# A change to a kernel

A Trainium2 kernel in Tile. Each change is traced through the code before it is run; then its result is given, and at the end why.

## The inputs

From the reference program:

~~~python
D_MODEL = 1024
BATCH = 1
SEQ = 2048
DEPTH = 1
MIX_WIDTH = D_MODEL
SB_WIDTH = D_MODEL // 2
SB_HEADS = 8
SB_HEAD_DIM = SB_WIDTH // SB_HEADS
POOL_WIDTH = MIX_WIDTH - SB_WIDTH
POOL_WINDOWS = (2, 4, 8, 16)
POOL_GROUPS = len(POOL_WINDOWS)
POOL_GROUP_DIM = POOL_WIDTH // POOL_GROUPS
IN_WIDTH = 3 * SB_WIDTH + POOL_WIDTH
D_FF = -(-8 * D_MODEL // (3 * 256)) * 256
Q_BLOCK = 128
N_MOD = 6
EPS = 1e-6
kernel_name = "hybrid_stickbreak_pool_block"
_drawn_inputs = setup_inputs
def setup_inputs(seed: int = 0) -> dict:
    key = jax.random.key(seed)
    ks = jax.random.split(key, 16)
    f32 = jnp.float32
    def nrm(k, shape, fan_in):
        return jax.random.normal(k, shape, f32) * fan_in ** -0.5
    def gain(k):
        return 1.0 + 0.05 * jax.random.normal(k, (DEPTH, D_MODEL), f32)
    return {
        "x": jax.random.normal(ks[0], (BATCH, SEQ, D_MODEL), f32),
        "c": jax.random.normal(ks[1], (BATCH, D_MODEL), f32),
        "w_cond": nrm(ks[2], (DEPTH, D_MODEL, N_MOD * D_MODEL), D_MODEL),
        "b_cond": 0.01 * jax.random.normal(ks[3], (DEPTH, N_MOD * D_MODEL), f32),
        "g_mix_pre": gain(ks[4]),
        "g_mix_post": gain(ks[5]),
        "w_in": nrm(ks[6], (DEPTH, D_MODEL, IN_WIDTH), D_MODEL),
        "w_pool": nrm(ks[7], (DEPTH, POOL_GROUPS, POOL_GROUP_DIM, POOL_GROUP_DIM), POOL_GROUP_DIM),
        "pool_scale": 1.0 + 0.1 * jax.random.normal(ks[8], (DEPTH, POOL_WIDTH), f32),
        "w_out": nrm(ks[9], (DEPTH, MIX_WIDTH, D_MODEL), MIX_WIDTH),
        "g_ffn_pre": gain(ks[10]),
        "g_ffn_post": gain(ks[11]),
        "w_gate": nrm(ks[12], (DEPTH, D_MODEL, D_FF), D_MODEL),
        "w_up": nrm(ks[13], (DEPTH, D_MODEL, D_FF), D_MODEL),
        "w_down": nrm(ks[14], (DEPTH, D_FF, D_MODEL), D_FF),
    }
def setup_inputs(seed=0):
    import zlib
    import numpy as np
    out = dict(_drawn_inputs(seed))
    spreads = {}
    factors = {'b_cond': 3.724}
    for name, (base, spread) in spreads.items():
        noise = np.random.default_rng([zlib.crc32(name.encode()), seed]).standard_normal(out[name].shape)
        drawn = base * np.exp(spread * noise) if base else spread * noise
        out[name] = __import__('jax').numpy.asarray(drawn.astype(out[name].dtype))
    for name, factor in factors.items():
        out[name] = (out[name] * factor).astype(out[name].dtype)
    return out
~~~

## The kernel

This version passes the check below.

~~~python
from contextlib import ExitStack
import concourse.bass as bass
import concourse.tile as tile
from concourse import mybir
from concourse.masks import make_identity
from concourse._compat import with_exitstack
F32 = mybir.dt.float32
F32R = mybir.dt.float32r
AF = mybir.ActivationFunctionType
ALU = mybir.AluOpType
ET = mybir.EngineType
PSUM = bass.MemoryType.PSUM
DRAM = bass.MemoryType.DRAM
P = 128
S = 2048
D = 1024
KC = D // P
HEADS = 8
DH = 64
SBW = 512
NG = 4
DFF = 2816
NF = DFF // P
TB = 512
NTB = S // TB
NT = S // P
EPS = 1e-6
NEG = -1e30
WT = 4
LAG = 2
OFF = 7
@with_exitstack
def block_kernel(ctx, tc, x, c, w_cond, b_cond, g_mix_pre, g_mix_post, w_in, w_pool,
                 pool_scale, w_out, g_ffn_pre, g_ffn_post, w_gate, w_up, w_down, out):
    nc = tc.nc
    CS, WS, WOS = nc.gpsimd, nc.gpsimd, 4
    xf = x[0]
    of = out[0]
    w_cond, w_in, w_out = w_cond[0], w_in[0], w_out[0]
    w_gate, w_up, w_down = w_gate[0], w_up[0], w_down[0]
    w_pool = w_pool[0]
    def raw(ap):
        return ap.bitcast(F32)
    def split(hi, lo, src, low=nc.vector):
        nc.scalar.copy(hi, src)
        low.tensor_tensor(lo, src, raw(hi), ALU.subtract)
    def rows(w):
        return w.rearrange("(kc p) n -> p kc n", p=P)
    def mm3(ps, terms, first=True, last=True):
        n = len(terms)
        for i, ((lh, ll), (rh, rl)) in enumerate(terms):
            nc.tensor.matmul(ps, lh, rh, start=first and i == 0, stop=False)
            nc.tensor.matmul(ps, lh, rl, start=False, stop=False)
            nc.tensor.matmul(ps, ll, rh, start=False, stop=last and i == n - 1)
    def open_pool(stack, name, bufs=1, side=None):
        kw = {"side": side} if side else {}
        return stack.enter_context(tc.tile_pool(name=name, bufs=bufs, reuse_waits="tile", **kw))
    dram = ctx.enter_context(tc.tile_pool(name="dram", bufs=1, space=DRAM))
    const = ctx.enter_context(tc.tile_pool(name="const", bufs=1))
    def dt(name, shape):
        return dram.tile(shape, F32, tag=name, name=name)
    qd = [[dt(f"qd{i}_{tb}", [2, P, TB]) for tb in range(NTB)] for i in range(4)]
    kd = [[dt(f"kd{i}_{tb}", [2, P, TB]) for tb in range(NTB)] for i in range(4)]
    vd = [dt(f"vd{i}", [TB, HEADS, P]) for i in range(NTB)]
    mtd = [dt(f"mtd{i}", [KC, P, TB]) for i in range(NTB)]
    x1d = [dt(f"x1d{i}", [P, D]) for i in range(NT)]
    h2d = [dt(f"h2d{i}", [P, KC, P]) for i in range(NT // 2)]
    f0d = [dt(f"f0d{i}", [P, TB]) for i in range(NT // 2)]
    gmd = dt("gmd", [P, D])
    gfd = dt("gfd", [P, D])
    ident = const.tile([P, P], F32, tag="ident", name="ident")
    make_identity(nc, ident)
    mhalf = const.tile([P, 1], F32, tag="mhalf", name="mhalf")
    nc.vector.memset(mhalf, -0.5)
    mods = {n: const.tile([P, KC], F32, tag=n, name=n) for n in ("am", "bm", "af", "bf")}
    def rstd_of(pool, ss, name):
        v = pool.tile([P, 1], F32, tag="rs_v", bufs=2, name=f"{name}_v")
        nc.vector.tensor_scalar(v, ss, 1.0 / D, EPS, ALU.mult, ALU.add)
        r = pool.tile([P, 1], F32, tag="rs_r", bufs=2, name=f"{name}_r")
        nc.gpsimd.tensor_tensor(r, v, mhalf, ALU.pow)
        return r
    def modulated_t(pool, new_ps, xs, a, b, name):
        for half in range(2):
            pt = new_ps(f"{name}_pt{half}")
            for j in range(4):
                kc = 4 * half + j
                nc.tensor.transpose(pt[:, j * P:(j + 1) * P], xs[:, kc * P:(kc + 1) * P], ident)
            h32 = pool.tile([P, 4, P], F32, tag="h32", bufs=2, name=f"{name}_h{half}")
            for j in range(4):
                kc = 4 * half + j
                if half:
                    nc.scalar.activation(h32[:, j, :], pt[:, j * P:(j + 1) * P], AF.Identity,
                                         bias=b[:, kc:kc + 1], scale=a[:, kc:kc + 1])
                else:
                    nc.vector.tensor_scalar(h32[:, j, :], pt[:, j * P:(j + 1) * P],
                                            a[:, kc:kc + 1], b[:, kc:kc + 1], ALU.mult, ALU.add)
            yield slice(4 * half, 4 * half + 4), h32
    ph1 = ExitStack()
    order = ExitStack()
    order.enter_context(tc.manual_schedule(engines={ET.PE, ET.Activation, ET.DVE, ET.Pool}))
    psp = ph1.enter_context(tc.tile_pool(name="ps1", bufs=2, space=PSUM, reuse_waits="tile"))
    c1 = open_pool(ph1, "c1")
    wst = open_pool(ph1, "wst", bufs=2)
    up = open_pool(ph1, "up")
    def psum(tag, bufs, name):
        return psp.tile([P, TB], F32, tag=tag, bufs=bufs, name=name)
    mm_ps = lambda name: psum("mm", 2, name)
    z_ps = lambda name: psum("z", 2, name)
    t_ps = lambda name: psum("wt", 2, name)
    av_ps = lambda name: psum("av", 2, name)
    ident_r = c1.tile([P, P], F32R, tag="ident_r", name="ident_r")
    nc.vector.tensor_copy(ident_r, ident)
    ones = c1.tile([P, P], F32, tag="ones", name="ones")
    nc.vector.memset(ones, 1.0)
    neg32 = c1.tile([P, P], F32, tag="neg32", name="neg32")
    nc.gpsimd.memset(neg32, 0.0)
    nc.gpsimd.affine_select(out=neg32, in_=neg32, compare_op=ALU.is_gt, fill=NEG, base=0,
                            pattern=[[-1, P]], channel_multiplier=1)
    neg_r = c1.tile([P, P], F32R, tag="neg_r", name="neg_r")
    nc.vector.tensor_copy(neg_r, neg32)
    rcnt = c1.tile([P, 16], F32, tag="rcnt", name="rcnt")
    for j in range(16):
        nc.gpsimd.memset(rcnt[:, j:j + 1], 1.0 / (j + 1))
    colv = c1.tile([P, 68], F32, tag="colv", name="colv")
    cs = c1.tile([P, KC], F32, tag="cs", name="cs")
    wp = [(c1.tile([P, P], F32R, tag=f"wph{g}", name=f"wph{g}"),
           c1.tile([P, P], F32R, tag=f"wpl{g}", name=f"wpl{g}")) for g in range(NG)]
    halo = [c1.tile([P, 16], F32, tag=f"halo{g}", name=f"halo{g}") for g in range(NG)]
    hts = ExitStack()
    ha = open_pool(hts, "ha", side="right")
    hb = open_pool(hts, "hb", side="right")
    pro = ExitStack()
    hc = open_pool(pro, "hc", side="right")
    tokp = open_pool(pro, "tok", bufs=2, side="right")
    condst = ExitStack()
    cond = open_pool(condst, "cond", bufs=2, side="right")
    ht = {}
    c_sb = cond.tile([P, KC], F32, tag="c", bufs=1, name="c_sb")
    nc.sync.dma_start(c_sb, c[0].rearrange("(p kc) -> p kc", p=P))
    vrows = cond.tile([P, P], F32, tag="vrows", bufs=1, name="vrows")
    nc.sync.dma_start(vrows[0:48, :], b_cond[0].rearrange("(r q) -> r q", q=P))
    nc.sync.dma_start(vrows[48:56, :], g_mix_pre[0].rearrange("(r q) -> r q", q=P))
    nc.sync.dma_start(vrows[56:64, :], g_ffn_pre[0].rearrange("(r q) -> r q", q=P))
    nc.sync.dma_start(vrows[64:68, :], pool_scale[0].rearrange("(r q) -> r q", q=P))
    nc.scalar.activation(cs, c_sb, AF.Sigmoid)
    nc.vector.tensor_tensor(cs, cs, c_sb, ALU.mult)
    tv = t_ps("tv")
    nc.tensor.transpose(tv[:, 0:68], vrows[0:68, :], ident[0:68, 0:68])
    nc.vector.tensor_copy(colv, tv[:, 0:68])
    wc_rows = w_cond.rearrange("(p kc) n -> p kc n", p=P)
    def cond_step(acc, part, kc):
        wc = cond.tile([P, D], F32, tag="wc", bufs=4, name=f"wc{part}_{kc}")
        nc.sync.dma_start(wc, wc_rows[:, kc, part * D:(part + 1) * D])
        if kc == 0:
            nc.vector.tensor_scalar_mul(acc, wc, cs[:, 0:1])
        elif part > 1 and kc % 2:
            nc.scalar.mul(wc, wc, cs[:, kc:kc + 1])
            nc.gpsimd.tensor_tensor(acc, acc, wc, ALU.add)
        else:
            nc.vector.scalar_tensor_tensor(acc, wc, cs[:, kc:kc + 1], acc, ALU.mult, ALU.add)
    def new_acc(part):
        return cond.tile([P, D], F32, tag="acc", bufs=2, name=f"acc{part}")
    def column_part(acc, part, dst):
        ps = t_ps(f"cp{part}")
        for kc in range(KC):
            nc.tensor.matmul(ps[:, kc:kc + 1], acc[:, kc * P:(kc + 1) * P], ones[:, 0:1],
                             start=True, stop=True)
        nc.vector.tensor_tensor(dst, ps[:, 0:KC], colv[:, part * KC:(part + 1) * KC], ALU.add)
    def scale_part(acc, part, dst, g0):
        column_part(acc, part, dst)
        nc.vector.scalar_tensor_tensor(dst, dst, 1.0, colv[:, g0:g0 + KC], ALU.add, ALU.mult)
    def gate_part(acc, part, g_post, dst):
        g = cond.tile([1, D], F32, tag="grow", bufs=1, name=f"gr{part}")
        nc.sync.dma_start(g, g_post)
        b = cond.tile([1, D], F32, tag="brow", bufs=1, name=f"br{part}")
        nc.sync.dma_start(b, b_cond[:, part * D:(part + 1) * D])
        o = cond.tile([P, D], F32, tag="wc", bufs=4, name=f"go{part}")
        for half in range(2):
            cols = slice(half * TB, (half + 1) * TB)
            ps = z_ps(f"gp{part}_{half}")
            nc.tensor.matmul(ps, ones, acc[:, cols], start=True, stop=False)
            nc.tensor.matmul(ps, ones[0:1, :], b[0:1, cols], start=False, stop=True)
            pg = z_ps(f"gg{part}_{half}")
            nc.tensor.matmul(pg, ones[0:1, :], g[0:1, cols], start=True, stop=True)
            nc.scalar.copy(o[:, cols], ps)
            nc.vector.tensor_tensor(o[:, cols], o[:, cols], pg, ALU.mult)
        nc.sync.dma_start(dst, o)
    def rest_of_cond():
        for part in (2, 3, 4, 5):
            acc = new_acc(part)
            for kc in range(KC):
                yield lambda: cond_step(acc, part, kc)
            if part == 2:
                yield lambda: gate_part(acc, part, g_mix_post, gmd)
            elif part == 3:
                yield lambda: column_part(acc, part, mods["bf"])
            elif part == 4:
                yield lambda: scale_part(acc, part, mods["af"], 56)
            else:
                yield lambda: gate_part(acc, part, g_ffn_post, gfd)
    def normed_rows(tb, j, xs=None):
        t0 = tb * TB + j * P
        xt = tokp.tile([P, D], F32, tag="xt", name=f"xt{tb}_{j}")
        nc.sync.dma_start(xt, xf[t0:t0 + P, :])
        if xs is None:
            xs = tokp.tile([P, D], F32, tag="xs", name=f"xs{tb}_{j}")
        ss = tokp.tile([P, 1], F32, tag="ss", name=f"ss{tb}_{j}")
        nc.scalar.activation(xs, xt, AF.Square, accum_out=ss)
        r = rstd_of(tokp, ss, f"x{tb}_{j}")
        nc.vector.tensor_scalar_mul(xs, xt, r)
        return xs
    def new_tokens(tb):
        pool = {0: ha, 1: hc, 2: hb, 3: ha}[tb]
        ht[tb] = (pool.tile([P, KC, TB], F32R, tag="hi", name=f"hth{tb}"),
                  pool.tile([P, KC, TB], F32R, tag="lo", name=f"htl{tb}"))
    def put_tokens(tb, j, xs):
        hi, lo = ht[tb]
        cols = slice(j * P, (j + 1) * P)
        for kcs, h32 in modulated_t(tokp, t_ps, xs, mods["am"], mods["bm"], f"x{tb}_{j}"):
            split(hi[:, kcs, cols], lo[:, kcs, cols], h32, nc.gpsimd if kcs.start == 0 else nc.vector)
            yield
    def token_ops(tb, normed=None):
        new_tokens(tb)
        for j in range(4):
            if normed is None:
                xs = normed_rows(tb, j)
                yield
            else:
                xs = normed[j]
            yield from put_tokens(tb, j, xs)
    def store_qk(tb, ps, dst, name):
        eh = wst.tile([P, TB], F32R, tag="eh", bufs=1, name=f"{name}_{tb}h")
        el = wst.tile([P, TB], F32R, tag="el", bufs=1, name=f"{name}_{tb}l")
        split(eh, el, ps)
        nc.sync.dma_start(dst[tb][0], raw(eh))
        nc.sync.dma_start(dst[tb][1], raw(el))
    def pool_ops(tb, ps, g):
        win = 2 << g
        u = up.tile([P, 16 + TB], F32, tag="u", name=f"u{g}_{tb}")
        def take():
            nc.scalar.copy(u[:, 16:], ps)
            nc.gpsimd.tensor_copy(u[:, 0:16], halo[g])
            nc.gpsimd.tensor_copy(halo[g], u[:, TB:TB + 16])
        yield take
        prev, step, ahead, n = u, 1, 1, 0
        while step < win:
            cur = up.tile([P, 16 + TB], F32, tag=f"us{n % 2}", name=f"us{g}_{tb}_{step}")
            yield lambda: nc.vector.tensor_tensor(cur[:, ahead:], prev[:, ahead:],
                                                  prev[:, ahead - step:16 + TB - step], ALU.add)
            prev, step, ahead, n = cur, 2 * step, ahead + 2 * step, n + 1
        m = up.tile([P, TB], F32, tag="um", name=f"um{g}_{tb}")
        def mean():
            nc.vector.scalar_tensor_tensor(m, prev[:, 16:], 1.0 / win, u[:, 16:], ALU.mult, ALU.subtract)
            if tb == 0:
                first = up.tile([P, 16], F32, tag="uf", name=f"uf{g}")
                nc.vector.tensor_tensor(first[:, 0:win], prev[:, 16:16 + win], rcnt[:, 0:win], ALU.mult)
                nc.vector.tensor_tensor(m[:, 0:win], first[:, 0:win], u[:, 16:16 + win], ALU.subtract)
        yield mean
        mh = up.tile([P, TB], F32R, tag="umh", name=f"umh{g}_{tb}")
        ml = up.tile([P, TB], F32R, tag="uml", name=f"uml{g}_{tb}")
        yield lambda: split(mh, ml, m)
        def finish():
            py = mm_ps(f"y{g}_{tb}")
            mm3(py, [(wp[g], (mh, ml))])
            y = up.tile([P, TB], F32, tag="um", name=f"uy{g}_{tb}")
            nc.vector.tensor_scalar_mul(y, py, colv[:, 64 + g:65 + g])
            nc.sync.dma_start(mtd[tb][4 + g], y)
        yield finish
    small = []
    def run_small():
        if small:
            op = next(small[0], None)
            if op is None:
                small.pop(0)
                run_small()
            else:
                op()
    base = {"q": 0, "k": SBW, "u": 3 * SBW}
    def chunk_load(chunk, th):
        kind, m = chunk
        nm = f"w{kind}{m}_{th}"
        w32 = wst.tile([P, KC, P], F32, tag="w32", name=f"{nm}_32")
        n0 = base[kind] + m * P
        nc.sync.dma_start(w32, rows(w_in)[:, :, n0:n0 + P])
        return (w32, wst.tile([P, KC, P], F32R, tag="wh", name=f"{nm}_h"),
                wst.tile([P, KC, P], F32R, tag="wl", name=f"{nm}_l"))
    def chunk_split(c, part):
        ks = slice(2 * part, 2 * part + 2)
        split(c[1][:, ks, :], c[2][:, ks, :], c[0][:, ks, :], nc.gpsimd)
    def pieces(th, chunks, tasks, loaded):
        loaded = dict(enumerate(loaded))
        for i, (n, tb) in enumerate(tasks):
            kind, m = chunks[n]
            hi, lo = ht[tb]
            nxt = tasks[i + 1][0] if i + 1 < len(tasks) else n
            if nxt != n and nxt not in loaded:
                loaded[nxt] = chunk_load(chunks[nxt], th)
                coming = loaded[nxt]
            else:
                coming = None
            w = loaded[n]
            ps = mm_ps(f"{kind}{m}_{tb}")
            for k in range(KC):
                mm3(ps, [((w[1][:, k, :], w[2][:, k, :]), (hi[:, k, :], lo[:, k, :]))],
                    first=k == 0, last=k == KC - 1)
                if coming and k % 2 == 0:
                    chunk_split(coming, k // 2)
                if k == KC - 1:
                    if kind == "u":
                        small.append(pool_ops(tb, ps, m))
                    else:
                        small.append(iter([lambda a=(tb, ps, (qd if kind == "q" else kd)[m], f"{kind}{m}"): store_qk(*a)]))
                run_small()
                yield
    def v_pieces(wvs, pool):
        for tb in range(NTB):
            hi, lo = ht[tb]
            for j in range(4):
                ps = mm_ps(f"v{tb}_{j}")
                cols = slice(j * P, (j + 1) * P)
                for k in range(KC):
                    mm3(ps, [((hi[:, k, cols], lo[:, k, cols]), (wvs[0][:, k, :], wvs[1][:, k, :]))],
                        first=k == 0, last=k == KC - 1)
                    if k == KC - 1:
                        small.append(iter([lambda a=(tb, j, ps, pool): store_v(*a)]))
                    run_small()
                    yield
    def store_v(tb, j, ps, pool):
        ve = pool.tile([P, HEADS, 2, DH], F32R, tag="ve", name=f"ve{tb}_{j}")
        split(ve[:, :, 0, :], ve[:, :, 1, :], ps.rearrange("p (h d) -> p h d", d=DH))
        nc.sync.dma_start(vd[tb][j * P:(j + 1) * P], raw(ve.rearrange("p h l d -> p h (l d)")))
    def drain_small():
        while small:
            run_small()
    def weave(main, sides):
        for n, _ in enumerate(main):
            for ops, first, every in sides:
                if n >= first and (n - first) % every == 0:
                    next(ops, None)
        for ops, _, _ in sides:
            for _ in ops:
                pass
    def rest_of_cond_ops():
        for op in rest_of_cond():
            op()
            yield
    chunks = [("u", g) for g in range(NG)] + [(kind, hp) for hp in range(4) for kind in "qk"]
    early = [hb.tile([P, 4, D], F32, tag=tag, name=f"early_{tag}") for tag in ("hi", "lo")]
    for g in range(NG):
        nc.gpsimd.memset(halo[g], 0.0)
    new_tokens(0)
    ready = [normed_rows(0, j, early[0][:, j, :]) for j in range(4)]
    loaded = [chunk_load(chunks[0], 0)]
    acc0, acc1 = new_acc(0), new_acc(1)
    for kc in range(KC):
        cond_step(acc0, 0, kc)
        if kc % 2:
            chunk_split(loaded[0], kc // 2)
    column_part(acc0, 0, mods["bm"])
    for kc in range(KC):
        cond_step(acc1, 1, kc)
    scale_part(acc1, 1, mods["am"], 48)
    loaded.append(chunk_load(chunks[1], 0))
    ready1 = []
    for j in range(4):
        for _ in put_tokens(0, j, ready[j]):
            pass
        chunk_split(loaded[1], j)
        ready1.append(normed_rows(1, j, early[1][:, j, :]))
    for g in range(NG):
        w32 = cond.tile([P, P], F32, tag="wp32", name=f"wp32_{g}")
        nc.sync.dma_start(w32, w_pool[g])
        split(wp[g][0], wp[g][1], w32, nc.gpsimd)
    tasks = [(0, 0), (1, 0), (0, 1), (1, 1)] + [(n, tb) for n in range(2, len(chunks)) for tb in range(2)]
    token1 = token_ops(1, ready1)
    next(token1)
    weave(pieces(0, chunks, tasks, loaded),
          [(token1, 0, 2), (rest_of_cond_ops(), 26, 3), (token_ops(2), 100, 6)])
    drain_small()
    condst.close()
    wvp = open_pool(pro, "wv", bufs=2, side="right")
    wvs = (wvp.tile([P, KC, SBW], F32R, tag="wvh", bufs=1, name="wvh"),
           wvp.tile([P, KC, SBW], F32R, tag="wvl", bufs=1, name="wvl"))
    for j in range(4):
        cols = slice(j * P, (j + 1) * P)
        w32 = wst.tile([P, KC, P], F32, tag="w32", name=f"wv32_{j}")
        nc.sync.dma_start(w32, rows(w_in)[:, :, 2 * SBW + j * P:2 * SBW + (j + 1) * P])
        split(wvs[0][:, :, cols], wvs[1][:, :, cols], w32)
    weave(v_pieces(wvs, wvp), [(token_ops(3), 34, 4)])
    drain_small()
    pro.close()
    att = open_pool(ph1, "att", bufs=2)
    kv = {}
    def block_loads(h, tb):
        hp, j = h // 2, h % 2
        r = slice(j * DH, (j + 1) * DH)
        kt = att.tile([P, TB], F32R, tag="kt", bufs=6, name=f"kt{h}_{tb}")
        vt = att.tile([P, 4, P], F32R, tag="vt", bufs=6, name=f"vt{h}_{tb}")
        kv[h, tb] = kt, vt
        qt = att.tile([P, 2, TB], F32R, tag="qt", name=f"qt{h}_{tb}")
        for l in range(2):
            half = slice(l * DH, (l + 1) * DH)
            nc.sync.dma_start(raw(qt[half]), qd[hp][tb][:, r, :].rearrange("l d t -> d l t"))
            nc.sync.dma_start(raw(kt[half]), kd[hp][tb][l, r, :])
        nc.sync.dma_start(raw(vt), vd[tb][:, h, :].rearrange("(b p) e -> p b e", p=P))
        return qt
    qts, prevs, avs, wss = {}, {}, {}, {}
    def weights_step(u, i):
        h, tb, sc = u
        diag = sc == tb
        kt, qt = kv[h, sc][0], qts[h, tb]
        L = (i + 1) * P if diag else TB
        nm = f"{h}_{tb}_{sc}_{i}"
        z = z_ps(f"z{nm}")
        keys = kt[:, 0:L]
        nc.tensor.matmul(z[:, 0:L], qt[:, 0, i * P:(i + 1) * P], keys, start=True, stop=False)
        nc.tensor.matmul(z[:, 0:L], qt[:, 1, i * P:(i + 1) * P], keys, start=False, stop=not diag)
        if diag:
            nc.tensor.matmul(z[:, i * P:L], ident_r, neg_r, start=False, stop=True)
        sg = att.tile([P, TB], F32, tag="sg", bufs=5, name=f"sg{nm}")
        nc.scalar.activation(sg[:, 0:L], z[:, 0:L], AF.Sigmoid, scale=0.125)
        nc.scalar.activation(z[:, 0:L], z[:, 0:L], AF.Sigmoid, scale=-0.125)
        pr = att.tile([P, TB + 1], F32, tag="pr", bufs=6, name=f"pr{nm}")
        if diag:
            nc.vector.memset(pr[:, L:L + 1], 1.0)
        else:
            nc.vector.tensor_copy(pr[:, L:L + 1], prevs[i][:, 0:1])
        nc.vector.tensor_tensor_scan(pr[:, 0:L][:, ::-1], z[:, 0:L][:, ::-1], sg[:, 0:L],
                                     pr[:, L:L + 1], ALU.mult, ALU.bypass)
        w = att.tile([P, TB], F32, tag="w", bufs=OFF + 4, name=f"w{nm}")
        nc.gpsimd.tensor_tensor(w[:, 0:L], sg[:, 0:L], pr[:, 1:L + 1], ALU.mult)
        prevs[i] = pr
        wss.setdefault(u, []).append(w)
    def turn_step(u, b):
        h, tb, sc = u
        i0 = b if sc == tb else 0
        lo0 = i0 * P
        nm = f"{h}_{tb}_{sc}_{b}"
        wt = t_ps(f"wt{nm}")
        for i in range(i0, 4):
            nc.tensor.transpose(wt[:, i * P:(i + 1) * P], wss[u][i][:, b * P:(b + 1) * P], ident)
        wh = att.tile([P, TB], F32R, tag="wth", bufs=WT, name=f"wth{nm}")
        wl = att.tile([P, TB], F32R, tag="wtl", bufs=WT, name=f"wtl{nm}")
        split(wh[:, lo0:], wl[:, lo0:], wt[:, lo0:])
        return wh, wl, lo0
    def values_step(u, b, wh, wl, lo0):
        h, tb, sc = u
        hp, j = h // 2, h % 2
        first = sc == tb and b == 0
        last = sc == 0 and b == 3
        if first:
            avs[h, tb] = av_ps(f"av{h}_{tb}")
        av = avs[h, tb]
        vb = kv[h, sc][1][:, b, :]
        nc.tensor.matmul(av[:, lo0:], vb, wh[:, lo0:], start=first, stop=False)
        nc.tensor.matmul(av[:, lo0:], vb, wl[:, lo0:], start=False, stop=last)
        if last:
            o1 = att.tile([DH, TB], F32, tag="o1", bufs=1, name=f"o1_{h}_{tb}")
            nc.scalar.copy(o1, av[DH:P, :])
            nc.vector.tensor_tensor(o1, av[0:DH, :], o1, ALU.add)
            nc.sync.dma_start(mtd[tb][hp, j * DH:(j + 1) * DH, :], o1)
    def unit_loads(u):
        h, tb, sc = u
        if sc == tb:
            qts[h, tb] = block_loads(h, tb)
    chunks = []
    for hp in range(4):
        chunks += [("q", hp), ("k", hp)]
        chunks += [("u", g) for g in {1: (0, 1), 3: (2, 3)}.get(hp, ())]
    def fillers():
        first = chunk_load(chunks[0], 1)
        for part in range(4):
            chunk_split(first, part)
        yield from pieces(1, chunks, [(n, tb) for n in range(len(chunks)) for tb in (2, 3)], [first])
        while small:
            run_small()
            yield
    fill = fillers()
    N_PIECES = 8 * 2 * len(chunks) + 10
    units = [(h, tb, sc) for h in range(HEADS) for tb in range(NTB) for sc in range(tb, -1, -1)]
    area = [2.5 if tb == sc else 4.0 for _, tb, sc in units]
    opst = ExitStack()
    wo, wo_next = None, 0
    END = 68
    START = 34
    for _ in range(START):
        next(fill)
    taken = START
    steps = [(u, i) for u in units for i in range(4)]
    waiting = []
    spent = 0.0
    for n in range(len(steps) + OFF):
        if n < len(steps):
            u, i = steps[n]
            if i == 0:
                unit_loads(u)
            weights_step(u, i)
            spent += 2.5 if u[1] == u[2] else 4.0
        if len(waiting) > LAG:
            values_step(*waiting.pop(0))
        if n >= OFF:
            u, b = steps[n - OFF]
            waiting.append((u, b, *turn_step(u, b)))
        goal = START + (N_PIECES - START) * spent / (4 * sum(area[:END]))
        while fill is not None and taken < goal:
            taken += 1
            if next(fill, 0) == 0:
                fill = None
        if fill is None and wo is None:
            hts.close()
            wop = open_pool(opst, "wo", side="right")
            wo = [(wop.tile([P, D], F32R, tag=f"woh{k}", name=f"woh{k}"),
                   wop.tile([P, D], F32R, tag=f"wol{k}", name=f"wol{k}")) for k in range(KC)]
        elif wo is not None and wo_next < KC and n % WOS == 0:
            w32 = wst.tile([P, D], F32, tag="w32", name=f"wo32_{wo_next}")
            nc.sync.dma_start(w32, w_out[wo_next * P:(wo_next + 1) * P, :])
            split(wo[wo_next][0], wo[wo_next][1], w32, WS)
            wo_next += 1
    for a in waiting:
        values_step(*a)
    assert fill is None and wo_next == KC
    order.close()
    ph1.close()
    psf = ctx.enter_context(tc.tile_pool(name="psf", bufs=8, space=PSUM, reuse_waits="tile"))
    f_ps = lambda name: psf.tile([P, TB], F32, tag="mm", name=name)
    ring = open_pool(ctx, "ring", bufs=2)
    SBT = S // 2
    NTS = SBT // P
    def ring_w(src, n):
        w32 = ring.tile([P, KC * P], F32, tag="w32", name=f"{n}_32")
        nc.sync.dma_start(w32.rearrange("p (k n) -> p k n", k=src.shape[1]), src)
        wh = ring.tile([P, KC * P], F32R, tag="wh", name=f"{n}_h")
        wl = ring.tile([P, KC * P], F32R, tag="wl", name=f"{n}_l")
        split(wh, wl, w32)
        return [w.rearrange("p (k n) -> p k n", k=src.shape[1]) for w in (wh, wl)]
    def new_h2(stack, sb):
        pool = open_pool(stack, f"h2{sb}")
        return (pool.tile([P, KC, SBT], F32R, tag="hi", name=f"h2h{sb}"),
                pool.tile([P, KC, SBT], F32R, tag="lo", name=f"h2l{sb}"))
    h2st = ExitStack()
    h2 = new_h2(h2st, 0)
    op2st = ExitStack()
    op = open_pool(op2st, "op2", bufs=2)
    gm = op.tile([P, D], F32, tag="gm", bufs=1, name="gm")
    nc.sync.dma_start(gm, gmd)
    def mix(T):
        tb, cols = T // 4, slice((T % 4) * P, (T % 4 + 1) * P)
        m32 = op.tile([P, KC, P], F32, tag="m32", bufs=1, name=f"m32_{T}")
        nc.sync.dma_start(m32, mtd[tb][:, :, cols].rearrange("k p t -> p k t"))
        mh = op.tile([P, KC, P], F32R, tag="mh", name=f"mh_{T}")
        ml = op.tile([P, KC, P], F32R, tag="ml", name=f"ml_{T}")
        split(mh, ml, m32)
        xt = op.tile([P, D], F32, tag="xt", bufs=3, name=f"xr{T}")
        nc.sync.dma_start(xt, xf[T * P:(T + 1) * P, :])
        pss = []
        for nh in range(2):
            ps = f_ps(f"mix{T}_{nh}")
            cs2 = slice(nh * TB, (nh + 1) * TB)
            mm3(ps, [((mh[:, k, :], ml[:, k, :]), (wo[k][0][:, cs2], wo[k][1][:, cs2])) for k in range(KC)])
            pss.append(ps)
        return xt, pss
    def after_mix(T, xt, pss):
        ss = op.tile([P, 2], F32, tag="ss", name=f"mss{T}")
        x1 = op.tile([P, D], F32, tag="x1", name=f"x1_{T}")
        halves = [slice(nh * TB, (nh + 1) * TB) for nh in range(2)]
        for nh in range(2):
            nc.scalar.activation(x1[:, halves[nh]], pss[nh], AF.Square, accum_out=ss[:, nh:nh + 1])
        nc.vector.tensor_tensor(ss[:, 0:1], ss[:, 0:1], ss[:, 1:2], ALU.add)
        r = rstd_of(op, ss[:, 0:1], f"mr{T}")
        for nh in range(2):
            nc.vector.scalar_tensor_tensor(x1[:, halves[nh]], pss[nh], r, gm[:, halves[nh]], ALU.mult, ALU.mult)
            nc.gpsimd.tensor_tensor(x1[:, halves[nh]], x1[:, halves[nh]], xt[:, halves[nh]], ALU.add)
        nc.sync.dma_start(x1d[T], x1)
        xs = op.tile([P, D], F32, tag="xt", bufs=3, name=f"x1s{T}")
        s2 = op.tile([P, 1], F32, tag="s2", name=f"s2_{T}")
        nc.scalar.activation(xs, x1, AF.Square, accum_out=s2)
        r2 = rstd_of(op, s2, f"fr{T}")
        nc.vector.tensor_scalar_mul(xs, x1, r2)
        return xs
    def put_h2(T, xs):
        cols = slice(T * P, (T + 1) * P)
        for kcs, h32 in modulated_t(op, f_ps, xs, mods["af"], mods["bf"], f"f{T}"):
            if T < NTS:
                split(h2[0][:, kcs, cols], h2[1][:, kcs, cols], h32)
            else:
                nc.sync.dma_start(h2d[T - NTS][:, kcs, :], h32)
    late = []
    for T in range(NT):
        m = mix(T)
        if T == NT - 1:
            opst.close()
        late.append((T, after_mix(T, *m)))
        if len(late) > 1:
            put_h2(*late.pop(0))
    def gate_up(sb, h2, G, tmp, before=None):
        for f in range(NF):
            pr = {}
            for wname, src in (("g", w_gate), ("u", w_up)):
                wh, wl = ring_w(rows(src)[:, :, f * P:(f + 1) * P], f"w{wname}{sb}_{f}")
                for tb in range(2):
                    cols = slice(tb * TB, (tb + 1) * TB)
                    ps = f_ps(f"ff{wname}{sb}_{f}_{tb}")
                    mm3(ps, [((wh[:, k, :], wl[:, k, :]), (h2[0][:, k, cols], h2[1][:, k, cols])) for k in range(KC)])
                    if wname == "g":
                        s = tmp.tile([P, TB], F32, tag="s", bufs=2, name=f"s{sb}_{f}_{tb}")
                        nc.scalar.activation(s, ps, AF.Silu)
                        pr[tb] = s
                    else:
                        nc.vector.tensor_tensor(G[:, f, cols], pr[tb], ps, ALU.mult)
    def down(sb, G, tmp, dn, between=None):
        gf = dn.tile([P, D], F32, tag="gf", bufs=1, name=f"gf{sb}")
        nc.sync.dma_start(gf, gfd)
        ss = dn.tile([P, NTS, 2], F32, tag="fss", bufs=1, name=f"fss{sb}")
        wd_rows = w_down.rearrange("(f p) n -> p f n", p=P)
        def first_half(t, ps):
            y = dn.tile([P, D], F32, tag="y", bufs=(2, 5)[sb], name=f"y0{sb}_{t}")
            nc.vector.tensor_copy(y[:, 0:TB], ps)
            nc.sync.dma_start(f0d[t], y[:, 0:TB])
            nc.scalar.activation(y[:, TB:], y[:, 0:TB], AF.Square, accum_out=ss[:, t, 0:1])
            nc.vector.tensor_scalar(ss[:, t, 0:1], ss[:, t, 0:1], 1.0 / D, EPS, ALU.mult, ALU.add)
        def fetch(t):
            x1 = dn.tile([P, D], F32, tag="x1", name=f"x1b{sb}_{t}")
            nc.sync.dma_start(x1, x1d[sb * NTS + t])
            y = dn.tile([P, D], F32, tag="y", bufs=(2, 5)[sb], name=f"y1{sb}_{t}")
            nc.sync.dma_start(y[:, 0:TB], f0d[t])
            return x1, y
        def norm(t, ps, x1, y):
            nc.scalar.activation(y[:, TB:], ps, AF.Square, accum_out=ss[:, t, 1:2])
            nc.vector.scalar_tensor_tensor(ss[:, t, 1:2], ss[:, t, 1:2], 1.0 / D, ss[:, t, 0:1], ALU.mult, ALU.add)
            nc.gpsimd.tensor_tensor(ss[:, t, 0:1], ss[:, t, 1:2], mhalf, ALU.pow)
        def finish(t, ps, x1, y):
            T = sb * NTS + t
            r = ss[:, t, 0:1]
            nc.vector.scalar_tensor_tensor(y[:, TB:], ps, r, gf[:, TB:], ALU.mult, ALU.mult)
            nc.vector.tensor_tensor(y[:, TB:], y[:, TB:], x1[:, TB:], ALU.add)
            nc.sync.dma_start(of[T * P:(T + 1) * P, TB:], y[:, TB:])
            nc.vector.scalar_tensor_tensor(y[:, 0:TB], y[:, 0:TB], r, gf[:, 0:TB], ALU.mult, ALU.mult)
            add = nc.vector if T == NT - 1 else nc.gpsimd
            add.tensor_tensor(y[:, 0:TB], y[:, 0:TB], x1[:, 0:TB], ALU.add)
            nc.sync.dma_start(of[T * P:(T + 1) * P, 0:TB], y[:, 0:TB])
        def g_split(pool, bufs, f, th):
            cols = slice(th * TB, (th + 1) * TB)
            gh = pool.tile([P, TB], F32R, tag="gh", bufs=bufs, name=f"gh{sb}_{nh}_{f}_{th}")
            gl = pool.tile([P, TB], F32R, tag="gl", bufs=bufs - 1, name=f"gl{sb}_{nh}_{f}_{th}")
            split(gh, gl, G[:, f, cols])
            return gh, gl
        def add_block(ps, i, f, g, w):
            cols = slice(i * P, (i + 1) * P)
            mm3(ps, [((g[0][:, cols], g[1][:, cols]), (w[0][:, f % 2, :], w[1][:, f % 2, :]))],
                first=f == 0, last=f == NF - 1)
        for nh in range(2):
            pss = [f_ps(f"dn{sb}_{nh}_{t}") for t in range(NTS)]
            held = 4 if sb == 1 and nh == 1 else 0
            kept = []
            for fp in range(NF // 2):
                w = ring_w(wd_rows[:, 2 * fp:2 * fp + 2, nh * TB:(nh + 1) * TB], f"wd{sb}_{nh}_{fp}")
                for f in (2 * fp, 2 * fp + 1):
                    if f >= NF - held:
                        kept.append((f, [g_split(dn, 2 * held + 1, f, th) for th in range(2)], w))
                        continue
                    for th in range(2):
                        g = g_split(tmp, 3, f, th)
                        for i in range(4):
                            add_block(pss[4 * th + i], i, f, g, w)
            if nh == 0 and between is not None:
                between()
            if nh == 0:
                for t in range(NTS):
                    first_half(t, pss[t])
                continue
            ahead = (1, 5)[sb]
            ready = [fetch(t) for t in range(ahead)]
            late = []
            with tc.manual_schedule(engines={ET.Activation, ET.DVE, ET.Pool}) if sb == 1 else ExitStack():
                for t in range(NTS):
                    for f, g, w in kept:
                        add_block(pss[t], t % 4, f, g[t // 4], w)
                    norm(t, pss[t], *ready[0])
                    late.append((t, pss[t], *ready.pop(0)))
                    if len(late) > sb:
                        finish(*late.pop(0))
                    if t + ahead < NTS:
                        ready.append(fetch(t + ahead))
                for a in late:
                    finish(*a)
    gst = ExitStack()
    put_h2(*late.pop(0))
    op2st.close()
    tmp = open_pool(gst, "tmp", side="right")
    gpool = open_pool(gst, "G", side="right")
    for sb in range(2):
        G = gpool.tile([P, NF, SBT], F32, tag="G", name=f"G{sb}")
        gate_up(sb, h2, G, tmp)
        h2st.close()
        with ExitStack() as dst:
            if sb == 0:
                h2st = ExitStack()
                h2 = new_h2(h2st, 1)
            dn = open_pool(dst, f"dn{sb}", bufs=(1, 5)[sb])
            def load_h2():
                for t in range(NTS):
                    hs = dn.tile([P, D], F32, tag="y", bufs=(2, 5)[sb], name=f"h2s{t}").rearrange("p (k t) -> p k t", k=KC)
                    nc.sync.dma_start(hs, h2d[t])
                    split(h2[0][:, :, t * P:(t + 1) * P], h2[1][:, :, t * P:(t + 1) * P], hs)
            down(sb, G, tmp, dn, load_h2 if sb == 0 else None)
    h2st.close()
    gst.close()
_INS = ["x", "c", "w_cond", "b_cond", "g_mix_pre", "g_mix_post", "w_in", "w_pool", "pool_scale",
        "w_out", "g_ffn_pre", "g_ffn_post", "w_gate", "w_up", "w_down"]
_OUT = ((1, S, D), "float32")
def kernel(**inputs):
    import numpy as _np
    import concourse.bacc as _bacc
    from concourse.bass_utils import run_bass_kernel_spmd as _run
    nc = _bacc.Bacc("TRN2", target_bir_lowering=False, num_devices=1)
    arrays, args = {}, []
    for name in _INS:
        a = _np.ascontiguousarray(inputs[name])
        arrays[f"in_{name}_dram"] = a
        args.append(nc.dram_tensor(f"in_{name}_dram", a.shape, mybir.dt.from_np(a.dtype), kind="ExternalInput").ap())
    o = nc.dram_tensor("out_0_dram", _OUT[0], F32, kind="ExternalOutput").ap()
    with tile.TileContext(nc) as tc:
        block_kernel(tc, *args, o)
    r = _run(nc, [arrays], core_ids=[0])
    return r.results[0]["out_0_dram"]
~~~

## The check

Each version is built for the chip and then run in the instruction-level simulator with its race detector on. The run must end, and the outputs must be finite and agree with the reference within bounds. A version can fail by a data race, a semaphore race, a deadlock, NaN or inf, wrong values, a read of memory that it has not written, or a refusal by the build. The simulator fills memory that was never written with NaN and refuses most reads of bytes that still belong to an earlier tile. Tile gives a tile its slot at its first write; tiles of one tag take their slots in the order in which the code first writes them, while other ready work may be reordered; a deadlock over slots is found when the kernel is built. The race detector takes semaphore waits and drains, with what follows from them, as order. Queue order serves between TensorE's matmuls and transposes, except in the row-tile case below; on another engine it does not order a compute instruction's write after an earlier compute instruction's read, whatever the distance. It also counts as data races, when nothing orders them, two engines on one PSUM bank and 32-partition quadrant, reads included; two matmuls from different row tiles of one tiling mode into one bank and quadrant; and two Pool instructions in which different Q7 cores both read or both write the same 16 partitions, the cores being counted from each operand's start partition. A wait on an engine's compute instruction covers its earlier compute instructions. Most reads of SBUF or PSUM bytes last written under another tensor's name are refused, padding included.

## Change 1, to the kernel above

~~~diff
--- before.py
+++ after.py
@@ -26,6 +26,7 @@
 NT = S // P
 EPS = 1e-6
 NEG = -1e30
+YGAP = 2
 WT = 4
 LAG = 2
 OFF = 7
@@ -85,7 +86,7 @@
             for j in range(4):
                 kc = 4 * half + j
                 nc.tensor.transpose(pt[:, j * P:(j + 1) * P], xs[:, kc * P:(kc + 1) * P], ident)
-            h32 = pool.tile([P, 4, P], F32, tag="h32", bufs=2, name=f"{name}_h{half}")
+            h32 = pool.tile([P, 4, P], F32, tag="h32", bufs=3, name=f"{name}_h{half}")
             for j in range(4):
                 kc = 4 * half + j
                 if half:
@@ -135,6 +136,7 @@
     condst = ExitStack()
     cond = open_pool(condst, "cond", bufs=2, side="right")
     ht = {}
+    lows = []
     c_sb = cond.tile([P, KC], F32, tag="c", bufs=1, name="c_sb")
     nc.sync.dma_start(c_sb, c[0].rearrange("(p kc) -> p kc", p=P))
     vrows = cond.tile([P, P], F32, tag="vrows", bufs=1, name="vrows")
@@ -190,6 +192,8 @@
             acc = new_acc(part)
             for kc in range(KC):
                 yield lambda: cond_step(acc, part, kc)
+            for _ in range(1):
+                yield lambda: None
             if part == 2:
                 yield lambda: gate_part(acc, part, g_mix_post, gmd)
             elif part == 3:
@@ -217,8 +221,16 @@
         hi, lo = ht[tb]
         cols = slice(j * P, (j + 1) * P)
         for kcs, h32 in modulated_t(tokp, t_ps, xs, mods["am"], mods["bm"], f"x{tb}_{j}"):
-            split(hi[:, kcs, cols], lo[:, kcs, cols], h32, nc.gpsimd if kcs.start == 0 else nc.vector)
+            eng = nc.gpsimd if kcs.start == 0 else nc.vector
+            def low(h=hi[:, kcs, cols], l=lo[:, kcs, cols], src=h32, eng=eng):
+                nc.scalar.copy(h, src)
+                eng.tensor_tensor(l, src, raw(h), ALU.subtract)
+            lows.append(low)
+            if len(lows) > 1:
+                lows.pop(0)()
             yield
+        if j == 3:
+            lows.pop(0)()
     def token_ops(tb, normed=None):
         new_tokens(tb)
         for j in range(4):
@@ -259,6 +271,8 @@
         mh = up.tile([P, TB], F32R, tag="umh", name=f"umh{g}_{tb}")
         ml = up.tile([P, TB], F32R, tag="uml", name=f"uml{g}_{tb}")
         yield lambda: split(mh, ml, m)
+        for _ in range(YGAP):
+            yield lambda: None
         def finish():
             py = mm_ps(f"y{g}_{tb}")
             mm3(py, [(wp[g], (mh, ml))])
@@ -266,9 +280,11 @@
             nc.vector.tensor_scalar_mul(y, py, colv[:, 64 + g:65 + g])
             nc.sync.dma_start(mtd[tb][4 + g], y)
         yield finish
-    small = []
+    small, urgent = [], []
     def run_small():
-        if small:
+        if urgent:
+            urgent.pop(0)()
+        elif small:
             op = next(small[0], None)
             if op is None:
                 small.pop(0)
@@ -307,9 +323,11 @@
                     chunk_split(coming, k // 2)
                 if k == KC - 1:
                     if kind == "u":
-                        small.append(pool_ops(tb, ps, m))
+                        ops = pool_ops(tb, ps, m)
+                        urgent.append(next(ops))
+                        small.append(ops)
                     else:
-                        small.append(iter([lambda a=(tb, ps, (qd if kind == "q" else kd)[m], f"{kind}{m}"): store_qk(*a)]))
+                        urgent.append(lambda a=(tb, ps, (qd if kind == "q" else kd)[m], f"{kind}{m}"): store_qk(*a))
                 run_small()
                 yield
     def v_pieces(wvs, pool):
@@ -322,15 +340,15 @@
                     mm3(ps, [((hi[:, k, cols], lo[:, k, cols]), (wvs[0][:, k, :], wvs[1][:, k, :]))],
                         first=k == 0, last=k == KC - 1)
                     if k == KC - 1:
-                        small.append(iter([lambda a=(tb, j, ps, pool): store_v(*a)]))
+                        urgent.append(lambda a=(tb, j, ps, pool): store_v(*a))
                     run_small()
                     yield
     def store_v(tb, j, ps, pool):
-        ve = pool.tile([P, HEADS, 2, DH], F32R, tag="ve", name=f"ve{tb}_{j}")
+        ve = pool.tile([P, HEADS, 2, DH], F32R, tag="ve", bufs=1, name=f"ve{tb}_{j}")
         split(ve[:, :, 0, :], ve[:, :, 1, :], ps.rearrange("p (h d) -> p h d", d=DH))
         nc.sync.dma_start(vd[tb][j * P:(j + 1) * P], raw(ve.rearrange("p h l d -> p h (l d)")))
     def drain_small():
-        while small:
+        while small or urgent:
             run_small()
     def weave(main, sides):
         for n, _ in enumerate(main):
@@ -374,19 +392,25 @@
     tasks = [(0, 0), (1, 0), (0, 1), (1, 1)] + [(n, tb) for n in range(2, len(chunks)) for tb in range(2)]
     token1 = token_ops(1, ready1)
     next(token1)
+    wvs = []
+    def v_weight_ops():
+        condst.close()
+        pool = open_pool(pro, "wv", bufs=2, side="right")
+        wvs.extend((pool, pool.tile([P, KC, SBW], F32R, tag="wvh", bufs=1, name="wvh"),
+                    pool.tile([P, KC, SBW], F32R, tag="wvl", bufs=1, name="wvl")))
+        for j in range(4):
+            cols = slice(j * P, (j + 1) * P)
+            w32 = pool.tile([P, KC, P], F32, tag="wv32", bufs=1, name=f"wv32_{j}")
+            nc.sync.dma_start(w32, rows(w_in)[:, :, 2 * SBW + j * P:2 * SBW + (j + 1) * P])
+            yield
+            for part in range(4):
+                ks = slice(2 * part, 2 * part + 2)
+                split(wvs[1][:, ks, cols], wvs[2][:, ks, cols], w32[:, ks, :])
+                yield
     weave(pieces(0, chunks, tasks, loaded),
-          [(token1, 0, 2), (rest_of_cond_ops(), 26, 3), (token_ops(2), 100, 6)])
+          [(token1, 0, 2), (rest_of_cond_ops(), 26, 3), (token_ops(2), 100, 6), (v_weight_ops(), 150, 2)])
     drain_small()
-    condst.close()
-    wvp = open_pool(pro, "wv", bufs=2, side="right")
-    wvs = (wvp.tile([P, KC, SBW], F32R, tag="wvh", bufs=1, name="wvh"),
-           wvp.tile([P, KC, SBW], F32R, tag="wvl", bufs=1, name="wvl"))
-    for j in range(4):
-        cols = slice(j * P, (j + 1) * P)
-        w32 = wst.tile([P, KC, P], F32, tag="w32", name=f"wv32_{j}")
-        nc.sync.dma_start(w32, rows(w_in)[:, :, 2 * SBW + j * P:2 * SBW + (j + 1) * P])
-        split(wvs[0][:, :, cols], wvs[1][:, :, cols], w32)
-    weave(v_pieces(wvs, wvp), [(token_ops(3), 34, 4)])
+    weave(v_pieces(wvs[1:], wvs[0]), [(token_ops(3), 34, 4)])
     drain_small()
     pro.close()
     att = open_pool(ph1, "att", bufs=2)
@@ -472,7 +496,7 @@
         for part in range(4):
             chunk_split(first, part)
         yield from pieces(1, chunks, [(n, tb) for n in range(len(chunks)) for tb in (2, 3)], [first])
-        while small:
+        while small or urgent:
             run_small()
             yield
     fill = fillers()
~~~

### Trace

1. The diff, in order.
 - `YGAP = 2` is a new constant.
 - `h32` goes from `bufs=2` to `bufs=3`, in `tok` and in `op2`.
 - `lows = []` is a new list.
 - `rest_of_cond` gains one empty op per part.
 - `put_tokens` defers each hi/lo split by one half and flushes at `j == 3`.
 - `pool_ops` gains two empty ops before `finish`.
 - `urgent` joins `small`; `take`, `store_qk` and `store_v` go there.
 - `ve` drops to `bufs=1`.
 - `drain_small` and the tail of `fillers` also test `urgent`.
 - The `wv` pool, its loads and its splits move into `v_weight_ops`, started at piece 150 of the first weave. The staging tile becomes `wv32` in `wv` instead of `w32` in `wst`.

2. Does the extra `h32` buffer fit with `wv`? In bytes per partition:
 - `const` 672, `c1` 6784, `wst` 28672, `up` 12544: left sum 48672.
 - `ha`+`hb`+`hc` 98304.
 - `tok`: 8192+8192+6144+192 = 22720.
 - `wv`: 2·16384+4096 (`wv32`)+4096 (`ve`, one buffer) = 40960.
 The total is 210656, against about 208 KiB. The attention phase of the passing version is 48672 + `att` 96448 + `ha`/`hb` 65536 = 210656 too, so this peak has already been allocated. While `cond` (about 34336) is open the sum is lower. In the mix phase: 672 + ring 24576 + `h2` 65536 + `op2` 51456 + `wo` 65536 = 207776. Space holds.

3. Are all of `cond`'s uses emitted before `condst.close()`? `rest_of_cond` now gives 4·(8+1+1) = 40 ops, pulled at n = 26, 29, …, 26+3·39 = 143. `v_weight_ops` first runs at n = 150. The last op, `gate_part` for part 5, is emitted at 143. The lambdas are called at once by `op()`, so late binding of `acc` and `part` does no harm. On the right side the stack is ha, hb, hc, tok, cond; `cond` is on top when closed, and `wv` enters `pro` above `tok`. The new tiles wait for releases of accesses that are already emitted. Closed.

4. Is the V weight complete before `v_pieces`? The first weave has 4+20 = 24 tasks, so 192 pieces. `v_weight_ops` gives 4·(1+4) = 20 steps at n = 150…188. Each `split` covers `ks` of two k-chunks over all four parts, so every one of the 8 chunks and 512 columns is written in both tiles. `wv32` has one buffer; load j+1 waits for the splits of j, emitted earlier. `weave(v_pieces(wvs[1:], wvs[0]), …)` evaluates the list after the weave: `[wvh, wvl]` and the pool, the right order. The ScalarE copies and VectorE subtractions still have SBUF operands, as before.

5. Can the deferred `low` be emitted after a matmul that reads `hi`/`lo`?
 - tb 0: eight halves in the loop; one `low` stays pending between calls, and j = 3 pops the last before `pieces` starts.
 - tb 1: `next(token1)` gives the first yield; n = 0…12 gives seven more; n = 14 flushes. Its first reader is task 2, piece 16.
 - tb 2: 12 yields at n = 100…166, flush at 172; the reader is in the V weave.
 - tb 3: 12 yields at n = 34…78, flush at 82; the reader is piece 96. The old `ha` contents, tb 0, are last read at V piece 31.
 The streams never overlap in `lows`, since each is empty before the next starts. The default arguments bind `h`, `l`, `src` and `eng` at once. At most two `h32` tiles are alive when a third is written, and their reads come earlier in the code than the reuse. `early_hi`/`early_lo` are read only by transposes emitted before the first `hth2` write. Closed.

6. `take` is now urgent, and `u` has one buffer. Can the next `take` be emitted before the previous group's `mean`, the last reader of `u`? Under `manual_schedule` the ACT copy would then wait on later DVE work. After `take`, group g has g+1 sums, `mean`, `split`, two empty ops and `finish`: g+6 ops. Each task gives 7 small slots (k = 0…6), and k = 7 goes to `urgent`.
 - u0_0, take at 7: 6 ops in 8…13. u1_0, take 15: 7 ops in 16…22. u0_1 and u1_1 likewise leave nothing.
 - u2_0, take 39: 7 of 8 done by 46; `finish` remains.
 - u2_1, take 47: that `finish` at 48, then three sums, `mean` at 52, `split`, one empty op by 54; two remain.
 - u3_0, take 55: two leftovers at 56, 57; four sums at 58…61; `mean` at 62.
 - u3_1, take 63: one piece after that `mean`.
 An exhausted generator costs no slot because `run_small` recurses. So `mean` always precedes the next `take`, by one piece at the tightest. In `fillers` the u2, u3 pairs follow q and k tasks with the queue empty, and the same counts apply for tb 2, 3. The order holds.

7. `urgent.append(next(ops))` runs `pool_ops` to its first yield, which only names `u`; its first write stays in `take`. That same `run_small` executes it, before `small` can resume `ops`. `halo[g]` is read and refreshed inside `take`, tb by tb.

8. PSUM tag `mm`, two buffers: `finish` takes one mid-task. The other task's `ps` has its reader (`take`, `store_qk` or `store_v`) emitted at its own k = 7, so the slot is freed by earlier code. `um` alternates m, y in the serial order of `small`; `umh`/`uml` are read by the `finish` before the next `split`. `eh`, `el` and `ve` with one buffer each wait only for accesses emitted earlier: a DMA, and for `eh` also the VectorE subtraction that reads it.

9. Does the longer filler still meet `assert fill is None and wo_next == KC`? At the last piece, backlog is 4 ops of u3_2 and 9 of u3_3, plus one empty trip: 192+14 = 206 yields. Exhaustion needs goal > 206: 34+168·spent/920 > 206, so spent > 941.9. Unit 68 ends at 920; six steps of 4.0 give 944 at n = 277. `wo` opens there; loads fall at n = 280, 284, …, 308, eight in all, inside `range(327)`. The assert holds.

10. Weighing: the riskiest new access is the urgent write of `u` in `take`, with u3's `mean` only one piece earlier; `yield mean` at piece 62 against `take` at 63 closes it. The early `condst.close()` is closed by 143 < 150. No remaining fault was found, so the forecast is a pass, the residual risk being space at a peak equal to the known one.

Verdict before the run: it passes the check (chance of passing: 90 in 100).

### Result

The version passed the check.

## Why change 1 passed

A near version deadlocked:

~~~text
DeadlockException: Deadlock detected!
Tile xt2_2_1595 (needed by I-1596, InstDMACopy from kernel.py::208) is waiting for a slot of tag 'xt' of pool 'tok' (bufs=2); all of that tag's slots are held by xt2_0_1309, xt2_1_1447.
Tile y3_1_1155 (needed by I-1156, InstMatmult from kernel.py::53) is waiting for a slot of tag 'mm' of pool 'ps1' (bufs=2); all of that tag's slots are held by q0_0_1065, q0_1_1124.
Tile wc4_4_1298 (needed by I-1299, InstDMACopy from kernel.py::155) is waiting for a slot of tag 'wc' of pool 'cond' (bufs=4); all of that tag's slots are held by wc4_0_1222, wc4_1_1247, wc4_2_1264, wc4_3_1284.
[cut]
~~~

From that version to this one (the hunks that bear on the fault; 3 others are left out):

~~~diff
--- before.py
+++ after.py
@@ -281,7 +281,9 @@
             nc.sync.dma_start(mtd[tb][4 + g], y)
         yield finish
-    small = []
+    small, urgent = [], []
     def run_small():
-        if small:
+        if urgent:
+            urgent.pop(0)()
+        elif small:
             op = next(small[0], None)
             if op is None:
@@ -322,7 +324,9 @@
                 if k == KC - 1:
                     if kind == "u":
-                        small.append(pool_ops(tb, ps, m))
+                        ops = pool_ops(tb, ps, m)
+                        urgent.append(next(ops))
+                        small.append(ops)
                     else:
-                        small.append(iter([lambda a=(tb, ps, (qd if kind == "q" else kd)[m], f"{kind}{m}"): store_qk(*a)]))
+                        urgent.append(lambda a=(tb, ps, (qd if kind == "q" else kd)[m], f"{kind}{m}"): store_qk(*a))
                 run_small()
                 yield
~~~

The place most easily broken is the two-slot PSUM tag `mm`, shared by the projection tiles and by `py` in `finish` (named `y{g}_{tb}`, so y3_1 in the message).

In the near version `store_qk` queued in `small` behind `pool_ops`. With two empty ops, u3 takes 10 ops against 8 per task. Counting from u2_0 at piece 39 puts u3_1's `finish` at piece 76, while q0_1 has been accumulating since 72 and q0_0's store would come only at 77. So y3_1_1155 (I-1156, a matmul) finds both slots held by q0_0_1065 and q0_1_1124. q0_0 is freed only after the DVE subtract in `split(eh, el, ps)`, emitted behind `nc.vector.tensor_scalar_mul(y, py, ...)`, which needs y3_1. `manual_schedule` keeps PE and DVE in code order, so the cycle closes; the DVE link is likely, as the message prints only the PE side. The `xt` and `wc` waits probably follow from it.

In the passing version `urgent` runs the store at its own k = 7: q0_0 at piece 71, u3_1's `finish` at 77. The original kernel had no gap: u3 took 8 ops and cleared at piece 70, before q0_0's store.

The deciding rule, that a tile takes its slot at its first write and that tiles of one tag are first written in code order, comes from the check's statement on Tile. That a slot stays held until all accesses of its tile are done is Tile's release rule, and the message shows both slots held.

The trace in hindsight. Step 8 decided it: the other task's tile has its reader "emitted at its own k = 7", so one `mm` slot is always released by code before `finish`. It did not name the DVE queue that makes the opposite order a cycle. Step 6 recounts correctly: u3_0's `mean` at piece 62, u3_1's `take` at 63. Steps 2, 3, 5 and 9 also recount: 210656 bytes, last op at 143, flushes at 14, 172 and 82, and `wo` opening at n = 277. The pass settles the space, slot and final-assert doubts for the simulator; behaviour on a chip is not run.

To carry over. When empty steps are added to a shared work queue under a manual schedule, recount whether any queued op claims a PSUM slot whose holder's reader sits behind it on an engine that op also uses.
